# A change to a kernel

A Trainium2 kernel in Tile. Each change is traced through the code before it is run; then its result is given, and at the end why.

## The inputs

From the reference program:

~~~python
D_MODEL = 1024
BATCH = 1
SEQ = 512
DEPTH = 1
N_HEADS = 8
N_KV_HEADS = 2
HEAD_DIM = 64
GQA_GROUP = N_HEADS // N_KV_HEADS
ATTN_DIM = N_HEADS * HEAD_DIM
KV_DIM = N_KV_HEADS * HEAD_DIM
WINDOW = 128
ATTN_BLOCK = 128
ROT_DIM = HEAD_DIM // 4
ROPE_THETA = 500000.0
CONV_DIM = D_MODEL // 2
CONV_WIDTH = 3
SPLIT_SIZES = (ATTN_DIM, KV_DIM, KV_DIM, CONV_DIM, CONV_DIM, CONV_DIM, D_MODEL, D_MODEL)
PROJ_WIDTH = sum(SPLIT_SIZES)
SPLIT_POINTS = tuple(int(v) for v in np.cumsum(SPLIT_SIZES)[:-1])
N_GROUPS = 4
EXPERTS_PER_GROUP = 8
N_EXPERTS = N_GROUPS * EXPERTS_PER_GROUP
TOP_K = 2
D_FF_EXPERT = D_MODEL // 4
MOE_BLOCK = 128
NORM_EPS = 1e-6
MASK_VALUE = -1e30
DEPTH_2 = 2
ROPE_DIM = HEAD_DIM // 4
Q_BLOCK = 128
D_FF = 4 * D_MODEL
A_HEADS = 8
A_NOPE = HEAD_DIM - ROPE_DIM
A_KV_RANK = 256
IDX_HEADS = 8
IDX_DIM = 64
TOPK_MAX = 256
B_HEADS = 8
C_HEADS = 16
C_KV_GROUPS = 2
C_HPG = C_HEADS // C_KV_GROUPS
CMP_LEN = 32
CMP_STRIDE = 16
CMP_HIDDEN = 2 * HEAD_DIM
def setup_inputs(seed=0):
    out = dict(first_inputs(seed))
    for name, value in second_inputs(seed + 1).items():
        if name != "x":
            out[name + "_2"] = value
    return out
def setup_inputs(seed=0):
    import zlib
    import numpy as np
    out = dict(_drawn_inputs(seed))
    spreads = {}
    factors = {'q_norm_g': 6.533,
     'k_norm_g': 6.849,
     'attn_sink': 8.0,
     'b_router_group': 7.468,
     'b_router_expert': 4.617,
     'attn_norm_2': 3.842,
     'a_kv_norm_2': 8.0,
     'a_kidx_norm_2': 6.146,
     'c_b_gate_2': 18.426,
     'c_pe_k_2': 134.875,
     'c_pe_v_2': 188.552,
     'final_norm_2': 22.824,
     'mlp_norm_2': 4.717}
    for name, (base, spread) in spreads.items():
        noise = np.random.default_rng([zlib.crc32(name.encode()), seed]).standard_normal(out[name].shape)
        drawn = base * np.exp(spread * noise) if base else spread * noise
        out[name] = __import__('jax').numpy.asarray(drawn.astype(out[name].dtype))
    for name, factor in factors.items():
        out[name] = (out[name] * factor).astype(out[name].dtype)
    return out
~~~

## The kernel

This version passes the check below. Parts that the changes do not touch are left out, as marked.

~~~python
import math
from collections import deque
from contextlib import ExitStack, nullcontext
import numpy as np
import concourse.bass as bass
import concourse.tile as tile
from concourse import mybir
from concourse._compat import with_exitstack
from concourse.masks import make_identity
F32 = mybir.dt.float32
F32R = mybir.dt.float32r
BF = mybir.dt.bfloat16
I32 = mybir.dt.int32
AF = mybir.ActivationFunctionType
OP = mybir.AluOpType
AX = mybir.AxisListType
T = 512
NT = 4
D = 1024
EPS = 1e-6
NEG = -1e30
ROPE_THETA = 500000.0
CAP = 48
M = 64 + CAP
HM = 72
NE = 32
# ... lines 27 to 32 left out
def flat(ap):
    return ap.rearrange("p a b -> p (a b)")
def bc_rows(src, n, rep=128):
    return bass.AP(tensor=src.tensor, offset=src.offset, ap=[[0, rep], [1, n]])
class Weights:
# ... lines 38 to 45 left out
        self.look = 4
        self.cuts = 2
        self.engines = None
    def add(self, key, shape, parts, whole=False):
# ... lines 50 to 99 left out
    def ahead(self):
        cut, dma = self.cuts, self.look
        n, r, f = self.limit or len(self.units), self.reserve, self.k.freeq
        def ready():
            return sum(u[3] is not True for u in self.units[self.n_take:self.n_cut])
        while self.n_cut < n and ready() < cut and len(f) >= r + 2 + (self.n_cut == self.n_dma):
            self.split()
        r += 2 * max(0, cut - ready())
        while self.n_dma < min(self.n_take + dma, n) and len(f) >= r + 1:
            self.dma()
# ... lines 110 to 120 left out
class Kern:
    def __init__(self, ctx, tc, I, out, dbg):
# ... lines 123 to 125 left out
        self.cst = ep(tc.tile_pool(name="cst", bufs=1))
        self.big = ep(tc.tile_pool(name="big", bufs=1))
        self.wk = ep(tc.tile_pool(name="wk", bufs=2))
        self.psum = ep(tc.tile_pool(name="psum", bufs=1, space=bass.MemoryType.PSUM))
        self.dram = ep(tc.tile_pool(name="dram", bufs=1, space=bass.MemoryType.DRAM))
# ... lines 131 to 134 left out
        self.W = Weights(self)
# ... lines 136 to 148 left out
    def bank(self, shape=(128, 512), dtype=F32):
        i = self.freeb.popleft()
        t = self.psum.tile(list(shape), dtype, tag=f"b{i}", name="ps")
        self.tag[id(t)] = (i, t)
        return t
    def free(self, *bs):
        for b in bs:
            i, _ = self.tag.pop(id(b))
            self.freeb.append(i)
    def need(self, n):
        self.W.reserve = n
# ... lines 160 to 172 left out
    def mm3(self, ps, ah, al, bh, bl, first, last):
        mm = self.nc.tensor.matmul
        mm(ps, ah, bh, start=first, stop=False)
        mm(ps, ah, bl, start=False, stop=False)
        mm(ps, al, bh, start=False, stop=last)
# ... lines 178 to 181 left out
    def tm_gen(self, key, xT, nk, n, evac, nu=None):
        banks = [self.bank() for _ in range(NT)]
# ... lines 184 to 234 left out
    def fm(self, keys, xT, nf, evac, pump=0, mix=None):
        n = 0
        for full in self.fm_gen(keys, xT, nf, evac):
# ... lines 238 to 240 left out
            elif mix and n < 6 and full is not None:
                next(mix)
                n += 1
    def fm_gen(self, keys, xT, nf, evac):
# ... lines 245 to 247 left out
        banks = [self.bank() for f in range(n)]
        c = 0
        def part(f, c0, c1):
            hl, s, b = hls[f // nf], slice(f % nf * 128, f % nf * 128 + 128), banks[f]
# ... lines 252 to 255 left out
        if len(keys) > 1:
            c = T // 2
            for f in range(n):
                yield from part(f, 0, c)
        for f in range(n):
            yield from part(f, c, T)
            evac(f, banks[f])
            self.free(banks[f])
# ... lines 264 to 266 left out
    def transposes(self, srcs, rows, evac):
        b = self.bank()
        for i, s in enumerate(srcs):
            self.nc.tensor.transpose(b[0:rows, i * 128:(i + 1) * 128], s, self.idf)
# ... lines 271 to 278 left out
    def norm_scale(self, src):
        st = self.wk.tile([128, 4], F32, name="nst", bufs=4)
        junk = self.wk.tile([128, D], BF, name="junk", tag="a2", bufs=8)
        self.nc.scalar.activation(junk, src, AF.Square, accum_out=st[:, 0:1])
        self.rsqrt(st[:, 2:3], st[:, 0:1], D, st[:, 1:2], st[:, 3:4])
        return st[:, 2:3]
    def rsqrt(self, dst, ss, n, a, b):
        v = self.nc.vector
        v.tensor_scalar(a, ss, 1.0 / n, EPS, op0=OP.mult, op1=OP.add)
        v.tensor_scalar(dst.bitcast(I32), a.bitcast(I32), -0.5, 1597463007.0, op0=OP.mult, op1=OP.add)
        v.tensor_scalar(a, a, -0.5, None, op0=OP.mult)
        for _ in range(3):
# ... lines 291 to 296 left out
    def gain(self, src, queue=None):
        g = self.wk.tile([128, D], F32, name="gB", bufs=1)
        (queue or self.nc.gpsimd).dma_start(g, bc_rows(src, D))
        return g
    def norm_T(self, gB, pool=True):
# ... lines 302 to 304 left out
        def step(t):
            xn = self.wk.tile([128, D], F32, name="xn", tag="a4", bufs=3)
            self.norm_rows(self.xr(t), gB, xn, pool)
            self.split_T(t, xn, hs, ls)
        return [(hs[k // 4][:, k % 4, :], ls[k // 4][:, k % 4, :]) for k in range(8)], step
    def norm_halves(self, gB, use):
        nc, wk, D2 = self.nc, self.wk, D // 2
        held = {}
        def square(x, dst):
            junk = wk.tile([128, D], BF, name="junk", tag="a2", bufs=8)
            nc.scalar.activation(junk[:, 0:D2], x, AF.Square, accum_out=dst)
        def pre(t, h):
            s = slice(h * D2, (h + 1) * D2)
            xn = wk.tile([128, D], F32, name="xn", tag="a4", bufs=3)
            st = wk.tile([128, 4], F32, name="nst", bufs=4)
            held[t] = xn, st
            square(self.xr(t)[:, s], st[:, 0:1])
            nc.vector.tensor_scalar(st[:, 1:2], st[:, 0:1], -0.5 / D, -0.5 * EPS, op0=OP.mult, op1=OP.add)
            nc.vector.tensor_tensor(xn[:, s], self.xr(t)[:, s], gB[:, s], op=OP.mult)
        def post(t, h):
            s, o = slice(h * D2, (h + 1) * D2), slice((1 - h) * D2, (2 - h) * D2)
            xn, st = held.pop(t)
            v, x = nc.vector, self.xr(t)
            p, b, a, r = [st[:, i:i + 1] for i in range(4)]
            square(x[:, o], p)
            v.scalar_tensor_tensor(a, p, -0.5 / D, b, op0=OP.mult, op1=OP.add)
            v.tensor_scalar(r.bitcast(I32), a.bitcast(I32), -0.5, 519526879.0, op0=OP.mult, op1=OP.add)
# ... lines 332 to 335 left out
            nc.scalar.activation(xn[:, s], xn[:, s], AF.Copy, scale=r)
# ... lines 337 to 344 left out
    def split_T(self, t, src, hs, ls):
        nc = self.nc
        for half in range(len(hs)):
            b = self.bank()
            for i in range(4):
                k = half * 4 + i
                nc.tensor.transpose(b[:, i * 128:(i + 1) * 128], src[:, k * 128:(k + 1) * 128], self.idf)
            bv = b.rearrange("p (k t) -> p k t", k=4)
            s = slice(t * 128, (t + 1) * 128)
            nc.scalar.copy(hs[half][:, :, s], bv)
            nc.vector.tensor_tensor(ls[half][:, :, s], bv, hs[half][:, :, s].bitcast(F32), op=OP.subtract)
            self.free(b)
    def xr(self, t):
        return self.x[t // 2][:, t % 2]
    def get_x(self, src, queue=None):
        self.x = [self.q([128, 2, D], F32, "x") for _ in range(2)]
        for t in range(NT):
            (queue or self.nc.scalar).dma_start(self.xr(t), src[t * 128:(t + 1) * 128])
    def park_x(self):
        for t in range(NT):
            self.nc.scalar.dma_start(self.xd[t * 128:(t + 1) * 128], self.xr(t))
        self.put(*self.x)
    def park_row(self, t):
        self.nc.scalar.dma_start(self.xd[t * 128:(t + 1) * 128], self.xr(t))
# ... lines 369 to 375 stand in the diff
        for t in tiles:
            x = v[:, t]
            c = self.rt[:, t, None, 0:16].to_broadcast([128, nh, 16])
            s1 = self.rt[:, t, None, 16:24].to_broadcast([128, nh, 8])
            s2 = self.rt[:, t, None, 24:32].to_broadcast([128, nh, 8])
            a = self.wk.tile([128, nh, 16], F32, name="ropa", tag="a1", bufs=3)
            b = self.wk.tile([128, nh, 16], F32, name="ropb", tag="a1", bufs=3)
            nc.vector.tensor_mul(a[:, :, 0:8], x[:, :, 8:16], s1)
# ... lines 384 to 386 left out
    def head_norm(self, v, n, nh, gB, scale=None):
        nc = self.nc
        st = self.wk.tile([128, 4, NT * nh], F32, name="hst", bufs=1)
        for t in range(NT):
            sq = self.wk.tile([128, nh * n], F32, name="hsq", tag="a2", bufs=8)
            sv = sq.rearrange("p (h n) -> p h n", h=nh)
            nc.vector.tensor_mul(sv, v[:, t], v[:, t])
            nc.vector.tensor_reduce(st[:, 0, t * nh:(t + 1) * nh], sv, axis=AX.X, op=OP.add)
        self.rsqrt(st[:, 2], st[:, 0], n, st[:, 1], st[:, 3])
        if scale is not None:
            nc.vector.tensor_scalar(st[:, 2], st[:, 2], scale, None, op0=OP.mult)
        for t in range(NT):
            x = v[:, t]
            nc.vector.tensor_mul(x, x, st[:, 2, t * nh:(t + 1) * nh, None].to_broadcast([128, nh, n]))
            nc.vector.tensor_mul(x, x, gB[:, None, :].to_broadcast([128, nh, n]))
    def prep_q(self, v, heads, q1):
        nc = self.nc
        for i, h in enumerate(heads):
            src = self.wk.tile([128, NT, 128], F32, name="qsrc", tag="a2", bufs=8)
# ... lines 406 to 408 left out
            def evac(b):
                nc.scalar.copy(q1[:, i, :], b)
            self.transposes([src[:, t, :] for t in range(NT)], 128, evac)
    def prep_k(self, v, heads, k1, k2):
        nc = self.nc
        for i, h in enumerate(heads):
            src = self.wk.tile([128, NT, 2, 64], F32, name="qsrc", tag="a2", bufs=8)
            lo = self.wk.tile([128, NT, 2, 64], F32, name="ksrc", tag="a2", bufs=8)
            x = v[:, :, h, None, :].to_broadcast([128, NT, 2, 64])
            nc.vector.tensor_copy(src.bitcast(F32R), x)
            nc.vector.tensor_tensor(lo, x, src, op=OP.subtract)
            self.transposes([flat(src[:, t]) for t in range(NT)], 128,
                            lambda b: nc.scalar.copy(k1[:, i, :], b))
            self.transposes([flat(lo[:, t]) for t in range(NT)], 128,
                            lambda b: nc.vector.tensor_copy(k2[:, i, :], b))
    def attend(self, items, pump=1, tail=None):
        for k, _ in enumerate(self.attending(items)):
            if k % pump == 0:
                self.pump(1)
            if tail and k >= 3 * len(items):
                for _ in range(2):
                    next(tail, None)
    def attending(self, items, depth=4):
        nc, wk = self.nc, self.wk
# ... lines 433 to 441 left out
        def tiles(s, g):
            a, i = items[s]
            c = 0
            for t in a.sg[g]:
                k0, k1 = a.keys(t)
                n = (k1 - k0) * 128
                yield t, k0, k1, slice(c, c + n)
                c += n
        def scores(s, g):
            a, i = items[s]
            while a.q1 is None:
                self.pump(1)
            kv = a.kv(i)
            b = S[s, g] = self.bank()
            for t, k0, k1, c in tiles(s, g):
                ts, ks = slice(t * 128, (t + 1) * 128), slice(k0 * 128, k1 * 128)
                masks = a.masks(t)
                nc.tensor.matmul(b[:, c], a.q1[:, i, ts], a.k1[:, kv, ks], start=True, stop=False)
                q2 = a.q1 if a.q2 is None else a.q2
# ... lines 461 to 464 left out
        def peak(s, g):
# ... lines 466 to 468 left out
            for t, _, _, c in tiles(s, g):
                nm = sm[s][:, 0, t:t + 1]
                if a.sink is None:
                    nc.vector.tensor_reduce(nm, S[s, g][:, c], axis=AX.X, op=OP.max, negate=True)
                else:
                    nc.vector.tensor_reduce(nm, S[s, g][:, c], axis=AX.X, op=OP.max)
                    nc.vector.tensor_scalar(nm, nm, a.sink[:, i:i + 1], -1.0, op0=OP.max, op1=OP.mult)
        def exps(s, g):
            a, i = items[s]
            if g == 0:
                P[s] = wk.tile([128, 1280], F32, name="P", tag="a4", bufs=3)
            b, m = S.pop((s, g)), sm[s]
            for t, _, _, c in tiles(s, g):
                p = cols(a, t)
                nc.scalar.activation(P[s][:, p:p + c.stop - c.start], b[:, c], AF.Exp, bias=m[:, 0, t:t + 1],
                                     accum_out=m[:, 1, t:t + 1])
                if a.sink is not None:
                    nc.scalar.activation(m[:, 2, t:t + 1], a.sink[:, i:i + 1], AF.Exp, bias=m[:, 0, t:t + 1])
            self.free(b)
        def shares(s, g):
# ... lines 489 to 491 left out
            u = slice(min(u), max(u) + 1, max(1, max(u) - min(u)))
            if a.sink is not None:
                nc.vector.tensor_tensor(m[:, 1, u], m[:, 1, u], m[:, 2, u], op=OP.add)
            nc.vector.reciprocal(m[:, 3, u], m[:, 1, u])
            for t, _, _, c in tiles(s, g):
# ... lines 497 to 499 left out
                nc.gpsimd.tensor_scalar(x, x, r, 1.0 if a.gate is None else a.gate[:, t, i:i + 1],
                                        op0=OP.mult, op1=OP.mult)
        def turn(s, g):
            a, i = items[s]
            b, c = self.bank(), 0
# ... lines 505 to 509 left out
            for j in a.pg[g]:
                t0, t1 = a.queries(j)
                js.append((j, t0, t1, c))
                for t in range(t0, t1):
                    p = cols(a, t) + (j - a.keys(t)[0]) * 128
                    nc.tensor.transpose(b[:, c:c + 128], P[s][:, p:p + 128], self.idf)
# ... lines 516 to 623 left out
class Trunk(Kern):
    def plan(self):
        I, W = self.I, self.W
# ... lines 627 to 691 left out
        W = self.W
# ... lines 693 to 701 left out
    def consts(self):
        nc, I, c = self.nc, self.I, self.cst
        self.W.reserve = 13
        self.xd = self.dram.tile([T + CAP, D], F32, name="xd")
        self.hd = self.dram.tile([T, D], F32, name="hd")
# ... lines 707 to 710 left out
        self.idf = c.tile([128, 128], F32, name="idf")
# ... lines 712 to 722 left out
        self.before = tri("before", BF, 1.0, 0.0, 1, -1)
# ... lines 724 to 726 left out
        self.onesb = c.tile([128, 128], BF, name="onesb")
        nc.vector.memset(self.onesb, 1.0)
    def consts2(self):
# ... lines 730 to 743 left out
        self.br = c.tile([128, 36], F32, name="br")
        nc.gpsimd.dma_start(self.br[:, 0:4], bc_rows(I["b_router_group"], 4))
        nc.gpsimd.dma_start(self.br[:, 4:36], bc_rows(I["b_router_expert"], 32))
        self.wr = c.tile([128, 8, 36], F32, name="wr")
# ... lines 748 to 750 left out
        for i, (st, base) in enumerate(((1, 0), (T, -CAP))):
# ... lines 752 to 765 left out
        self.even = c.tile([128, 2], F32, name="even")
# ... lines 767 to 775 left out
    def mixer1(self):
# ... lines 777 to 783 left out
        kt_ = self.wk.tile([128, NT, 2, 64], F32, name="k", tag="a2", bufs=8)
        v, vv = self.q([128, NT, 2, 64], F32, "v"), self.q([128, NT, 1, 128], F32R, "vv")
        self.tm("q", xT, 4, 512, lambda t, b: nc.vector.tensor_copy(flat(qt[:, t]), b))
        def kv_evac(t, b):
            nc.vector.tensor_copy(kt_[:, t], b[:, 0:128].rearrange("p (h c) -> p h c", h=2))
            bv = b[:, 128:256].rearrange("p (h c) -> p h c", h=2)
            nc.scalar.copy(v[:, t], bv[:, 0:1].to_broadcast([128, 2, 64]))
            nc.scalar.copy(vv[:, t, :, 0:64], bv[:, 1:2])
# ... lines 792 to 796 left out
        def prep():
# ... lines 798 to 802 left out
            self.head_norm(qt, 64, 8, self.qg, scale=0.125)
# ... lines 804 to 808 left out
        self.bg.append(prep())
        ch, cl = self.q([128, 4, T], F32R, "cTh"), self.q([128, 4, T], F32R, "cTl")
        cu = self.q([128, 4, T], F32, "cu")
        self.W.reserve = 3
        cx, up = cu[:, 0:2], cu[:, 2:4]
        cw = self.wk.tile([4, T], F32, name="cwr", tag="a2", bufs=8)
# ... lines 815 to 817 left out
        b = self.bank()
        for f in range(4):
            nc.tensor.transpose(b[:, f * 4:f * 4 + 4], cw[:, f * 128:(f + 1) * 128], self.idf[0:4, 0:4])
        nc.vector.tensor_copy(flat(self.cw), b[:, 0:16])
        self.free(b)
        for u in range(2):
            self.fm(f"cx{u}", xT, 2, lambda f, b: nc.scalar.copy(cx[:, f], b), pump=1)
            self.fm(f"cc{u}", xT, 2, lambda f, b: nc.vector.tensor_mul(up[:, f], b, cx[:, f]), pump=1)
            def cb_evac(f, b):
                g = u * 2 + f
                cv = self.wk.tile([128, T], F32, name="cv", tag="a2", bufs=8)
                w = self.cw[:, g]
                nc.vector.tensor_scalar(cv, up[:, f], w[:, 1:2], w[:, 3:4], op0=OP.mult, op1=OP.add)
                for z, (d, x) in ((0, (slice(1, T), slice(0, T - 1))), (2, (slice(0, T - 1), slice(1, T)))):
# ... lines 832 to 834 left out
                nc.scalar.copy(ch[:, g], cv)
# ... lines 836 to 839 left out
        self.W.reserve = 7
# ... lines 841 to 852 left out
        self.bg.append(prep2())
# ... lines 854 to 856 left out
        def ga():
            sg[0].append(self.q([128, 4, T], F32, "sg"))
# ... lines 859 to 862 left out
        self.W.reserve = 5
        self.dump("attn", oh.bitcast(F32))
        next(ga0, None)
        for z in (0, 1, 1):
            sg[z].append(self.q([128, 4, T], F32, "sg"))
        g8 = self.wk.tile([8, 128], F32, name="g8", tag="a1", bufs=3)
        nc.gpsimd.dma_start(g8, self.I["norm2_g"].rearrange("o (k p) -> (o k) p", p=128))
        b = self.bank()
        nc.tensor.transpose(b[:, 0:8], g8, self.idf[0:8, 0:8])
        nc.vector.tensor_tensor(self.wr, self.wr, b[:, 0:8, None].to_broadcast([128, 8, 36]), op=OP.mult)
# ... lines 873 to 881 left out
        self.W.reserve = 6
# ... lines 883 to 886 left out
        for u in range(2):
            def ap_evac(f, b):
                nc.vector.tensor_mul(sg[0][u][:, f], b, sg[0][u][:, f])
            def cp_evac(f, b):
# ... lines 891 to 893 left out
                nc.scalar.copy(mh[u][:, f], s)
# ... lines 895 to 901 left out
        self.W.look, self.W.cuts = 16, 2
        banks = [[self.bank() for _ in range(2)] for _ in range(NT)]
        def part(hl, u, n, t):
            s = slice(t * 128, (t + 1) * 128)
            for k in range(4):
                self.mm3(banks[t][n], mh[u][:, k, s], ml[u][:, k, s], hl[0][:, k], hl[1][:, k], u + k == 0, u * k == 3)
        for n in range(2):
            hl = self.W.take(f"wo{n}/0")
            for t in range(NT):
                part(hl, 0, n, t)
            self.W.done(hl)
        self.put(mh[0], ml[0])
        self.route_begin()
        us = [self.W.take(f"wo{n}/1") for n in range(2)]
        self.W.cuts, self.W.look = 0, 11
        self.W.ahead()
# ... lines 918 to 959 stand in the diff
        self.pos = c.tile([128, NT, 2], F32, name="pos")
        self.key = c.tile([128, NT, 2], F32, name="key")
        self.gate = c.tile([128, NT, 2], F32, name="gate")
        self.gidx = c.tile([2 * CAP, NE // 2], I32, name="gidx")
        self.sidx = c.tile([2 * CAP, NE], I32, name="sidx")
# ... lines 965 to 1002 stand in the diff
        ps = slice(2 * p, 2 * p + 2)
        s = wk.tile([128, 10, 2], F32, name="rs", bufs=2)
        oh = wk.tile([128, 2, 4], F32, name="rw", bufs=2)
        top = wk.tile([128, 2, 8], F32, name="rt8", bufs=2)
        ix = wk.tile([128, 2, 8], mybir.dt.uint32, name="rix", bufs=2)
        ef = wk.tile([128, 2, 2], F32, name="ref", bufs=2)
        pr = wk.tile([128, 2, 2, NE], F32, name="rv", tag="a1", bufs=3)
        ER = wk.tile([128, 3, 2, 2 * NE], F32, name="rE", tag="a2", bufs=8)
        E, RI, RG = [ER[:, i].rearrange("p t (k e) -> p t k e", k=2) for i in range(3)]
        self.RI[p], self.RG[p] = RI, RG
        def bc(x, n):
            return x[:, :, None].to_broadcast([128, 2, n])
        G = L[:, :, 0:4]
        red(s[:, 0], G, axis=AX.X, op=OP.max)
        tt(oh, G, bc(s[:, 0], 4), op=OP.is_equal)
        stt(oh, oh, -1000.0, self.io8[:, None, 0:4].to_broadcast([128, 2, 4]), op0=OP.mult, op1=OP.add)
        red(s[:, 1], oh, axis=AX.X, op=OP.min)
        tt(oh, oh, bc(s[:, 1], 4), op=OP.not_equal)
        lm = pr[:, 0]
        stt(lm.rearrange("p t (g e) -> p t g e", g=4), oh[:, :, :, None].to_broadcast([128, 2, 4, 8]), NEG,
            L[:, :, 4:36].rearrange("p t (g e) -> p t g e", g=4), op0=OP.mult, op1=OP.add)
        for t in range(2):
            nc.vector.max(top[:, t], lm[:, t])
        for t in range(2):
            nc.vector.max_index(ix[:, t], top[:, t], lm[:, t])
        nc.vector.tensor_copy(ef, ix[:, :, 0:2])
# ... lines 1029 to 1036 stand in the diff
            nc.tensor.matmul(o, self.before, self.C[:, t], start=True, stop=t == 0)
            for y in range(t):
                nc.tensor.matmul(o, self.onesb, self.C[:, y], start=False, stop=y == t - 1)
        tt(RI, E, self.tok[:, ps, None, None].to_broadcast([128, 2, 2, NE]), op=OP.mult)
        pos = self.pos[:, ps]
        bv = b[:, 0:2 * NE].rearrange("p (t e) -> p t e", t=2)
        tt(pr, E, bv[:, :, None, :].to_broadcast([128, 2, 2, NE]), op=OP.mult)
        self.free(b)
        red(pos, pr, axis=AX.X, op=OP.add)
        P1 = self.P1[p] = wk.tile([128, 4, 2 * CAP], F32, name="P1", tag="a2", bufs=8)
        tt(P1, pos.rearrange("p t k -> p (t k)")[:, :, None].to_broadcast([128, 4, 2 * CAP]),
           flat(self.io64)[:, None, :].to_broadcast([128, 4, 2 * CAP]), op=OP.is_equal)
        def rest():
            tt(oh, G, bc(s[:, 0], 4), op=OP.subtract)
            tt(s[:, 2:4].rearrange("p k t -> p t k"), top[:, :, 0:2], top[:, :, 0:1].to_broadcast([128, 2, 2]),
# ... lines 1052 to 1054 left out
            red(s[:, 4], oh, axis=AX.X, op=OP.add)
            tt(s[:, 5], s[:, 2], s[:, 3], op=OP.add)
            tt(s[:, 5], s[:, 4], s[:, 5], op=OP.mult)
            nc.vector.reciprocal(s[:, 6], s[:, 5])
            for k in range(2):
                tt(self.gate[:, ps, k], s[:, 2 + k], s[:, 6], op=OP.mult)
            tt(RG, E, self.gate[:, ps, :, None].to_broadcast([128, 2, 2, NE]), op=OP.mult)
            tt(pr, E, self.io32[:, 1, None, None, :].to_broadcast([128, 2, 2, NE]), op=OP.mult)
            red(self.key[:, ps], pr, axis=AX.X, op=OP.add)
            tt(self.key[:, ps], self.key[:, ps], pos, op=OP.add)
# ... lines 1065 to 1084 stand in the diff
            for i in range(4):
                self.tabled = self.nc.tensor.matmul(b[0:2 * CAP, 0:NE], self.P1[p][:, i], R[p][:, i // 2, i % 2],
# ... lines 1087 to 1093 stand in the diff
    def moe(self):
        nc, c, wk = self.nc, self.cst, self.wk
        self.put(*self.x)
        XT = {}
        self.W.reserve = 5
        self.W.limit = [u[0] for u in self.W.units].index("bv/0")
        self.W.look, self.W.cuts = 16, 0
        self.W.ahead()
# ... lines 1102 to 1110 stand in the diff
                in_offset=bass.IndirectOffsetOnAxis(ap=self.gidx[:, p:p + 1], axis=0))
        def xt(p):
            xg = rows[:, p % 2]
            for half in range(2):
# ... lines 1115 to 1122 stand in the diff
                    bv = b[:, 0:8 * CAP].rearrange("p (k e c) -> p k e c", k=4, e=2)[:, :, e]
# ... lines 1124 to 1130 stand in the diff
        def mm2(b, x, h, lo, first, last):
            nc.tensor.matmul(b[0:M], x, h, start=first, stop=False)
            return nc.tensor.matmul(b[0:M], x, lo, start=False, stop=last)
        def both(dst, b):
            nc.scalar.copy(dst, b[64:M])
            nc.vector.tensor_tensor(dst, b[0:CAP], dst, op=OP.add)
        def up(e):
            self.W.look = max(3, int(17 - 1.2 * e))
            self.W.cuts = 2 if e < 8 else 1
            b = self.bank()
            for i in range(2):
                hl = self.W.take(f"gu{e}/{i}")
                x = XT.pop((e, i))
                for k in range(4):
                    ins = mm2(b.rearrange("p (w f) -> p w f", w=2), x[:, k], hl[0][:, :, k], hl[1][:, :, k], i + k == 0,
                              i + k == 4)
                if i == 0:
# ... lines 1148 to 1153 stand in the diff
            both(gu, b)
            self.free(b)
            nc.scalar.activation(sl, gu[:, 0:256], AF.Silu)
            nc.vector.scalar_tensor_tensor(hid[0:CAP], gu[:, 256:512], self.gsl[0:CAP, e:e + 1], sl, op0=OP.mult,
                                           op1=OP.mult)
            H[e] = hid
            self.W.done(hl)
            return ins
        def hidT(e):
            b = self.bank()
            hid = H[e]
            for i in range(2):
                nc.tensor.transpose(b[:, i * 128:(i + 1) * 128], hid[:, i * 128:(i + 1) * 128], self.idf)
            bv = b[:, 0:256].rearrange("p (k c) -> p k c", k=2)
            H[e] = hq = wk.tile([128, 2, HM], F32, name="hT", tag="a1", bufs=3)
            nc.scalar.copy(hq, bv[:, :, 0:HM])
            self.free(b)
        def down(e):
            hq = H.pop(e)
            w = self.W.take(f"dn{e}")
            y = wk.tile([CAP, D], F32, name="y", tag="a4", bufs=3)
            for n in range(2):
                b = self.bank()
                s = slice(n * 512, (n + 1) * 512)
                for k in range(2):
                    nc.tensor.matmul(b[0:HM], hq[:, k], w[0][:, k, s], start=k == 0, stop=k == 1)
                if n:
                    nc.scalar.copy(y[:, s], b[0:CAP])
                else:
                    nc.vector.tensor_copy(y[:, s], b[0:CAP])
                self.free(b)
            if e >= NE - 3:
                self.need(5)
            self.W.done(w)
            nc.gpsimd.indirect_dma_start(
# ... lines 1189 to 1194 stand in the diff
            self.W.ahead()
        b = self.bank()
        for t in range(NT):
# ... lines 1198 to 1215 stand in the diff
        hidT(NE - 1)
        down(NE - 1)
        self.put(rows)
        self.overflow()
        self.W.look, self.W.cuts = 4, 2
        xT, step = self.norm_T(self.gain(self.I["attn_norm_2"][0]), False)
        self.get_x(self.xd, nc.sync)
        for t in range(NT):
            step(t)
        self.put(*self.x)
        self.W.limit = [u[0] for u in self.W.units].index("bq0")
        return xT
    def overflow(self):
        nc, wk, tc, I = self.nc, self.wk, self.tc, self.I
        with tc.If(self.most > CAP):
            h2 = [self.q([128, 2, D], F32, "oh2") for _ in range(2)]
            for t in range(NT):
                nc.sync.dma_start(h2[t // 2][:, t % 2], self.hd[t * 128:(t + 1) * 128])
            gu = [self.q([128, 4, T], F32, "ogu") for _ in range(2)]
            dn = self.q([128, 2, D], F32, "odn")
            oh = self.q([128, NT, 3, 128], F32, "ooh")
            xg = self.q([128, 8 + NT, 128], F32, "oxg")
            xgT, gT = xg[:, 0:8], xg[:, 8:8 + NT]
            yq = self.q([128, 2, D], F32, "oy")
            y, hid, sl, hT = yq[:, 0], yq[:, 1, 0:256], yq[:, 1, 256:512], yq[:, 1, 512:768]
# ... lines 1241 to 1244 left out
            nc.vector.tensor_scalar(key[:, 1], self.pos, float(CAP), -1e6, op0=OP.is_lt, op1=OP.mult)
            nc.vector.tensor_tensor(key[:, 0], self.key, key[:, 1], op=OP.add)
            key = key[:, 0]
            with tc.For_i(0, NE, 1) as e:
                for i in range(2):
                    ks = slice(4 * i, 4 * i + 4)
# ... lines 1251 to 1254 left out
                for blk in range(4):
# ... lines 1256 to 1264 left out
                    for half in range(2):
                        b = self.bank()
                        for i in range(4):
                            c = (half * 4 + i) * 128
                            for t in range(NT):
                                nc.tensor.matmul(b[:, i * 128:(i + 1) * 128], h2[t // 2][:, t % 2, c:c + 128],
                                                 oh[:, t, 2], start=t == 0, stop=t == NT - 1)
                        nc.vector.tensor_copy(flat(xgT[:, half * 4:half * 4 + 4]), b)
                        self.free(b)
                    b = self.bank()
# ... lines 1275 to 1279 left out
                    b = self.bank()
                    for i in range(2):
                        nc.tensor.transpose(b[:, i * 128:(i + 1) * 128], hid[:, i * 128:(i + 1) * 128], self.idf)
                    nc.vector.tensor_copy(hT, b[:, 0:256])
                    self.free(b)
                    for n in range(2):
                        s = slice(n * 512, (n + 1) * 512)
                        b = self.bank()
                        for k in range(2):
                            nc.tensor.matmul(b, hT[:, k * 128:(k + 1) * 128], dn[:, k, s], start=k == 0, stop=k == 1)
                        nc.vector.tensor_copy(y[:, s], b)
                        self.free(b)
                    self.transposes([oh[:, t, 0] for t in range(NT)], 128,
                                    lambda b: nc.vector.tensor_copy(flat(gT), b))
                    for t in range(NT):
                        z = wk.tile([128, D], F32, name="oz", tag="a4", bufs=3)
                        for n in range(2):
                            s = slice(n * 512, (n + 1) * 512)
                            b = self.bank()
# ... lines 1299 to 1302 left out
            self.put(*gu, dn, oh, xg, yq, *h2)
    def mlp(self, l, xT):
        nc, wk = self.nc, self.wk
        sub, add = OP.subtract, OP.add
        H = T // 2
        for c in range(4):
            B2, S31, S24 = [[self.q([128, 4, T], F32R, f"hT{i}") for i in "hl"] for _ in range(3)]
            A11 = [wk.tile([128, 4, H], F32R, name="a11", tag="a4", bufs=3) for _ in "hl"]
            z = {}
            def split(dst, k, x):
                nc.scalar.copy(dst[0][:, k], x)
                nc.vector.tensor_tensor(dst[1][:, k], x, dst[0][:, k].bitcast(F32), op=sub)
            def evac(g, b):
                k = g // 2
                r = wk.tile([128, T], F32, name="relu", tag="a2", bufs=8)
                s = z[g % 2] = wk.tile([128, T], F32, name="cv", tag="a2", bufs=8)
# ... lines 1319 to 1321 left out
                if g % 2 == 0:
                    split(A11, k, s[:, 0:H])
                    z["y"] = y = wk.tile([128, T], F32, name="cv", tag="a2", bufs=8)
# ... lines 1325 to 1330 left out
                w = wk.tile([128, T], F32, name="cv", tag="a2", bufs=8)
# ... lines 1332 to 1344 left out
            lo, hi = slice(0, H), slice(H, T)
# ... lines 1346 to 1349 left out
            banks = {}
            order = self.late if c == 3 else self.order
            def product(o, i, hl):
                at, th, n = home[o]
                new = (at, i) not in banks
                if new:
                    banks[at, i] = self.bank()
                b, (a, cols) = banks[at, i], left[o]
                s = slice(cols.start + i * 128, cols.start + (i + 1) * 128)
                for k in range(4):
                    mm = nc.tensor.matmul
# ... lines 1361 to 1406 left out
        nc, wk = self.nc, self.wk
        self.need(12)
        self.W.engines = (nc.vector, nc.vector)
# ... lines 1410 to 1467 left out
        self.W.limit = None
# ... lines 1469 to 1539 left out
        self.W.look = 3
# ... lines 1541 to 1560 left out
        self.W.look = 2
# ... lines 1562 to 1605 left out
        self.W.look = 4
        self.put(*qk, av, avv, sc_q)
        self.W.engines = None
# ... lines 1609 to 1611 left out
        for _ in abo:
# ... lines 1613 to 1618 left out
        nc, wk = self.nc, self.wk
# ... lines 1620 to 1627 left out
        nc, wk = self.nc, self.wk
        pt, w1t, _ = w
# ... lines 1630 to 1666 left out
    def mixer3(self, xT):
        nc, wk, I = self.nc, self.wk, self.I
# ... lines 1669 to 1750 left out
        def cmp(z):
# ... lines 1752 to 1766 left out
            st = wk.tile([128, 3, NT * 4], F32, name="cst", bufs=2)
# ... lines 1768 to 1833 left out
        self.W.cuts = 1
# ... lines 1835 to 1878 left out
        for k, _ in enumerate(steps):
# ... lines 1880 to 1887 left out
        for _ in co:
# ... lines 1889 to 1940 left out
~~~

## The check

Each version is built for the chip and then run in the instruction-level simulator with its race detector on. The run must end, and the outputs must be finite and agree with the reference within bounds. A version can fail by a data race, a semaphore race, a deadlock, NaN or inf, wrong values, a read of memory that it has not written, or a refusal by the build. The simulator fills memory that was never written with NaN and refuses most reads of bytes that still belong to an earlier tile. Tile gives a tile its slot at its first write; tiles of one tag take their slots in the order in which the code first writes them, while other ready work may be reordered; a deadlock over slots is found when the kernel is built.

## Change 1, to the kernel above

~~~diff
--- before.py
+++ after.py
@@ -369,7 +369,7 @@
     def add_x(self, n):
         def evac(t, b):
             xs = self.xr(t)[:, n * 512:(n + 1) * 512]
-            self.nc.vector.tensor_tensor(xs, b, xs, op=OP.add)
+            return self.nc.vector.tensor_tensor(xs, b, xs, op=OP.add)
         return evac
     def rope(self, v, nh, tiles=range(NT)):
         nc = self.nc
@@ -918,42 +918,46 @@
         for t in range(NT):
             for n in range(2):
                 part(us[n], 1, n, t)
-                self.add_x(n)(t, banks[t][n])
+                with self.after(self.hold if t == NT - 1 and n else None):
+                    self.added = self.add_x(n)(t, banks[t][n])
                 self.free(banks[t][n])
-                if t == NT - 1 and n == 0:
-                    self.route_step(t - 1)
+                if t == NT - 1:
+                    if n == 0:
+                        self.route_step(t - 1)
                     with self.tc.high_priority(400):
-                        self.route_half(t)
+                        self.route_half(t, n)
             if 0 < t < NT - 1:
                 self.route_step(t - 1)
         self.put(mh[1], ml[1])
         for hl in us:
             self.W.done(hl)
-        self.route_step(NT - 1)
+        with self.tc.high_priority(400):
+            self.route(1, self.L)
+            self.tables()
         self.dump("x1", self.x)
-    def logits(self, x, b):
-        nc, wk = self.nc, self.wk
-        for half in range(2):
-            hT = wk.tile([128, 4, 128], F32, name="hT", tag="a2", bufs=8)
-            bt = self.bank()
-            for i in range(4):
-                k = half * 4 + i
-                nc.tensor.transpose(bt[:, i * 128:(i + 1) * 128], x[:, k * 128:(k + 1) * 128], self.idf)
-            (nc.scalar.copy if half else nc.vector.tensor_copy)(flat(hT), bt)
-            self.free(bt)
-            for i in range(4):
-                k = half * 4 + i
-                mm = nc.tensor.matmul(b, hT[:, i], self.wr[:, k], start=k == 0, stop=k == 7)
-            yield mm
+    def logits(self, x, b, half, ins=None):
+        nc = self.nc
+        hT = self.wk.tile([128, 4, 128], F32, name="hT", tag="a2", bufs=8)
+        bt = self.bank()
+        for i in range(4):
+            k = half * 4 + i
+            nc.tensor.transpose(bt[:, i * 128:(i + 1) * 128], x[:, k * 128:(k + 1) * 128], self.idf)
+        with self.after(ins):
+            nc.scalar.copy(flat(hT), bt)
+        self.free(bt)
+        for i in range(4):
+            k = half * 4 + i
+            mm = nc.tensor.matmul(b, hT[:, i], self.wr[:, k], start=k == 0, stop=k == 7)
+        return mm
+    def after(self, ins):
+        return nullcontext() if ins is None else self.tc.issue_after(ins.ins)
     def warm(self, n, ins):
-        nc = self.nc
         b = self.bank()
-        with self.tc.issue_after(ins.ins):
+        with self.after(ins):
             for _ in range(n):
-                ins = nc.tensor.matmul(b, self.onesb, self.onesb[:, None, :].to_broadcast([128, 4, 128]),
-                                       start=True, stop=True)
+                self.nc.tensor.matmul(b, self.onesb, self.onesb[:, None, :].to_broadcast([128, 4, 128]),
+                                      start=True, stop=True)
         self.free(b)
-        return ins
     def route_begin(self):
         c = self.cst
         self.C = c.tile([128, NT, NE], BF, name="C")
@@ -965,38 +969,63 @@
         self.gsl = c.tile([2 * CAP, NE], F32, name="gsl")
         self.gB2 = self.gain(self.I["norm2_g"])
         self.P1, self.RI, self.rests, self.RG = {}, {}, [], {}
-        self.half = []
     def route_step(self, t):
         with self.tc.high_priority(400):
             self.route_tile(t)
-    def route_half(self, t):
-        i = t % 2
-        if i == 0:
-            self.lb = self.bank()
-            self.L = self.wk.tile([128, 2, 36], F32, name="rL", bufs=2)
-        self.half.append(self.logits(self.xr(t), self.lb[:, i * 36:(i + 1) * 36]))
-        next(self.half[0])
+    def routed_rows(self, t):
+        h = self.wk.tile([128, D], F32, name="h2", tag="a4", bufs=3)
+        return h, [y.rearrange(f, k=8) for y, f in ((h, "p (k q) -> p q k"), (self.xr(t), "p (q k) -> p q k"),
+                                                    (self.gB2, "p (q k) -> p q k"))]
+    def route_rows(self, t, h, r):
+        self.nc.scalar.activation(h, h, AF.Copy, scale=r)
+        self.nc.scalar.dma_start(self.hd[t * 128:(t + 1) * 128], h)
+        self.park_row(t)
     def route_tile(self, t):
         nc, wk = self.nc, self.wk
         i = t % 2
-        if not self.half:
-            self.route_half(t)
-        x, o = self.xr(t), self.lb[:, i * 36:(i + 1) * 36]
-        self.logged = next(self.half.pop())
+        if i == 0:
+            self.L = wk.tile([128, 2, 36], F32, name="rL", bufs=2)
+        x, b = self.xr(t), self.bank()
+        o = b[:, 0:36]
+        h, (hk, xk, gk) = self.routed_rows(t)
+        self.hold = nc.vector.tensor_tensor(hk, xk, gk, op=OP.mult)
+        for half in range(2):
+            self.logits(x, o, half)
         r = self.norm_scale(x)
-        nc.vector.scalar_tensor_tensor(self.L[:, i], o, r, self.br, op0=OP.mult, op1=OP.add)
-        h = wk.tile([128, D], F32, name="h2", tag="a4", bufs=3)
-        hk, xk, gk = h.rearrange("p (k q) -> p q k", k=8), x.rearrange("p (q k) -> p q k", k=8), self.gB2.rearrange(
-            "p (q k) -> p q k", k=8)
-        nc.vector.tensor_tensor(hk, xk, gk, op=OP.mult)
-        nc.scalar.activation(h, h, AF.Copy, scale=r)
-        nc.scalar.dma_start(self.hd[t * 128:(t + 1) * 128], h)
-        self.park_row(t)
+        rL = nc.vector.scalar_tensor_tensor(self.L[:, i], o, r, self.br, op0=OP.mult, op1=OP.add)
+        if t == NT - 2:
+            self.rL = rL
+        self.free(b)
+        self.route_rows(t, h, r)
         if i == 1:
-            self.free(self.lb)
             self.route(t // 2, self.L)
-        if t == NT - 1:
-            self.tables()
+    def route_half(self, t, n):
+        nc, wk, v, D2 = self.nc, self.wk, self.nc.vector, D // 2
+        if n == 0:
+            self.part = self.bank(), self.routed_rows(t), wk.tile([128, 4], F32, name="nst", bufs=4)
+        b, (h, (hk, xk, gk)), st = self.part
+        x, o, q, s = self.xr(t), b[:, 0:36], slice(n * 64, n * 64 + 64), slice(n * D2, (n + 1) * D2)
+        with self.after(self.added):
+            m = v.tensor_tensor(hk[:, q], xk[:, q], gk[:, q], op=OP.mult)
+        if n == 0:
+            with self.after(self.rL), self.after(self.hold):
+                self.hold = v.tensor_scalar(st[:, 3:4], st[:, 3:4], 0.0, None, op0=OP.mult) if 0 else m
+        junk = wk.tile([128, D], BF, name="junk", tag="a2", bufs=8)
+        sq = nc.scalar.activation(junk[:, 0:D2], x[:, s], AF.Square, accum_out=st[:, n:n + 1])
+        self.logged = self.logits(x, o, n, sq if n else None)
+        if n == 0:
+            return
+        p0, p, a, r = [st[:, i:i + 1] for i in range(4)]
+        with self.after(m):
+            v.tensor_scalar(a, p0, EPS * D, p, op0=OP.add, op1=OP.add)
+            v.tensor_scalar(a, a, -0.5 / D, None, op0=OP.mult)
+            v.tensor_scalar(r.bitcast(I32), a.bitcast(I32), -0.5, 519526879.0, op0=OP.mult, op1=OP.add)
+            for _ in range(3):
+                v.scalar_tensor_tensor(p, r, a, r, op0=OP.mult, op1=OP.mult)
+                v.scalar_tensor_tensor(r, p, 1.5, r, op0=OP.add, op1=OP.mult)
+            v.scalar_tensor_tensor(self.L[:, t % 2], o, r, self.br, op0=OP.mult, op1=OP.add)
+        self.free(b)
+        self.route_rows(t, h, r)
     def route(self, p, L):
         nc, wk = self.nc, self.wk
         tt, red, stt = nc.vector.tensor_tensor, nc.vector.tensor_reduce, nc.vector.scalar_tensor_tensor
@@ -1029,8 +1058,6 @@
         tt(E, ef[:, :, :, None].to_broadcast([128, 2, 2, NE]),
            self.io32[:, 0, None, None, :].to_broadcast([128, 2, 2, NE]), op=OP.is_equal)
         tt(self.C[:, ps], E[:, :, 0], E[:, :, 1], op=OP.add)
-        if p:
-            self.warm(8, self.logged)
         b = self.bank()
         for i in range(2):
             t, o = 2 * p + i, b[:, i * NE:(i + 1) * NE]
@@ -1065,20 +1092,21 @@
         self.rests.append(rest)
     def tables(self):
         nc = self.nc
-        with self.tc.issue_after(self.logged.ins):
-            b = self.table(self.RI)
-        self.warm(20, self.tabled)
+        b = self.table(self.RI)
+        self.warm(24, self.tabled)
         x = self.wk.tile([2 * CAP, 2, NE], F32, name="tmp", tag="a1", bufs=3)
         u, v = x[:, 0], x[:, 1]
         stt = nc.vector.scalar_tensor_tensor
         nc.vector.tensor_scalar(u, b[0:2 * CAP, 0:NE], 0.0, self.spare[0:2 * CAP, 0:1], op0=OP.is_equal, op1=OP.mult)
         stt(v, u, -1.0, b[0:2 * CAP, 0:NE], op0=OP.add, op1=OP.add)
         nc.vector.tensor_scalar(u[:, 0:NE:2], v[:, 0:NE:2], self.even[0:2 * CAP, 0:1], None, op0=OP.mult)
-        stt(self.gidx, v[:, 1:NE:2], self.even[0:2 * CAP, 1:2], u[:, 0:NE:2], op0=OP.mult, op1=OP.add)
-        self.routed = nc.vector.tensor_copy(self.sidx, v)
+        self.placed = stt(self.gidx, v[:, 1:NE:2], self.even[0:2 * CAP, 1:2], u[:, 0:NE:2], op0=OP.mult, op1=OP.add)
+        with self.after(self.placed):
+            self.routed = nc.vector.tensor_copy(self.sidx, v)
         self.free(b)
         for f in self.rests:
-            f()
+            with self.after(self.routed):
+                f()
     def table(self, R):
         b = self.bank()
         for p in range(2):
@@ -1087,7 +1115,7 @@
                                                     start=p == 0 and i == 0, stop=p == 1 and i == 3)
         return b
     def gates(self, ins):
-        with self.tc.issue_after(ins.ins):
+        with self.after(ins):
             b = self.table(self.RG)
         self.nc.scalar.copy(self.gsl, b[0:2 * CAP, 0:NE])
         self.free(b)
@@ -1102,9 +1130,6 @@
         rows = self.q([2 * CAP, 2, D], F32, "xg")
         self.W.reserve = 0
         self.W.look, self.W.cuts = 16, 2
-        with self.tc.issue_after(self.routed.ins):
-            self.W.ahead()
-        self.W.look, self.W.cuts = 17, 2
         def load(p):
             nc.gpsimd.indirect_dma_start(
                 out=rows[:, p % 2], out_offset=None, in_=self.hd[:, :], bounds_check=T - 1, oob_is_err=False,
@@ -1115,8 +1140,8 @@
                 b = self.bank()
                 for i in range(4):
                     k = half * 4 + i
-                    ins = nc.tensor.transpose(b[:, i * 2 * CAP:(i + 1) * 2 * CAP], xg[:, k * 128:(k + 1) * 128],
-                                              self.idf[0:2 * CAP, 0:2 * CAP])
+                    nc.tensor.transpose(b[:, i * 2 * CAP:(i + 1) * 2 * CAP], xg[:, k * 128:(k + 1) * 128],
+                                        self.idf[0:2 * CAP, 0:2 * CAP])
                 for e in range(2):
                     x = XT[2 * p + e, half] = wk.tile([128, 4, M], F32R, name="xgT", tag="a2", bufs=8)
                     nc.gpsimd.memset(x[:, :, CAP:64].bitcast(F32), 0.0)
@@ -1124,7 +1149,6 @@
                     nc.scalar.copy(x[:, :, 0:CAP], bv)
                     nc.vector.tensor_tensor(x[:, :, 64:M], bv, x[:, :, 0:CAP].bitcast(F32), op=OP.subtract)
                 self.free(b)
-            return ins
         H = {}
         hid0 = c.tile([128, 256], F32, name="hid")
         nc.gpsimd.memset(hid0, 0.0)
@@ -1148,6 +1172,8 @@
                     self.W.done(hl)
                     if e > 0:
                         hidT(e - 1)
+            if e == 0:
+                self.gates(ins)
             gu = wk.tile([CAP, 512], F32, name="gu", tag="a2", bufs=8)
             hid = hid0
             sl = wk.tile([CAP, 256], F32, name="sl", tag="a1", bufs=3)
@@ -1189,6 +1215,13 @@
                 out=self.xd[:, :], in_=y, in_offset=None, compute_op=OP.add,
                 out_offset=bass.IndirectOffsetOnAxis(ap=self.sidx[0:CAP, e:e + 1], axis=0))
         load(0)
+        flag = wk.tile([128, 1], F32, name="flag", bufs=1)
+        nc.gpsimd.memset(flag, 0.0)
+        with self.after(self.routed):
+            lit = nc.vector.tensor_scalar(flag, flag, 1.0, None, op0=OP.add)
+        with self.after(lit):
+            self.W.ahead()
+        self.W.look, self.W.cuts = 17, 2
         load(1)
         mark = nc.sync.dma_start(self.scr, self.gidx[0:1, 0:1])
         with self.tc.issue_after(mark.ins), self.tc.issue_after(self.routed.ins):
@@ -1198,18 +1231,19 @@
             nc.tensor.matmul(b[0:1, 0:NE], self.onesb[:, 0:1], self.C[:, t], start=t == 0, stop=t == NT - 1)
         mf = wk.tile([1, 1], F32, name="ovf", bufs=1)
         mi = wk.tile([1, 1], I32, name="ovi", bufs=1)
-        nc.vector.tensor_reduce(mf, b[0:1, 0:NE], axis=AX.X, op=OP.max)
-        nc.vector.tensor_copy(mi, mf)
+        with self.after(self.routed):
+            nc.vector.tensor_reduce(mf, b[0:1, 0:NE], axis=AX.X, op=OP.max)
+            nc.vector.tensor_copy(mi, mf)
         self.free(b)
         self.most = nc.values_load(mi[0:1, 0:1], min_val=0, max_val=T)
-        self.gates(xt(0))
+        xt(0)
         load(2)
         for e in range(NE):
             ins = up(e)
             if e > 0:
                 down(e - 1)
             if e % 2 == 0 and e + 2 < NE:
-                with nullcontext() if e else self.tc.issue_after(ins.ins):
+                with self.after(None if e else ins):
                     xt(e // 2 + 1)
                 if e // 2 + 3 < NE // 2:
                     load(e // 2 + 3)
~~~

### Trace

1. The hunks, in order.
- `add_x`: `evac` returns its instruction.
- Tail of `mixer1`: the last add is queued after `self.hold`; `route_half(t, n)` runs for both n at t = 3; `route(1, self.L)` and `tables()` are called directly. `logits` becomes a plain function per half, with both copies on ScalarE. New helper `after`.
- `route_begin` drops `self.half`. New `routed_rows`, `route_rows`. `route_tile` takes its own bank per tile. `route_half` is rewritten: tags "a4", "nst", "a2", one bank held over two calls, an inline rsqrt.
- `route`: `warm(8)` removed.
- `tables`: `warm(24)`, new ordering edges around `gidx`, `sidx`, `rests`.
- `gates`: uses `after`.
- `moe`: the first `W.ahead()` moves below `load(0)`; `xt` returns nothing.
- `up`: `gates(ins)` at e = 0.
- New tile `flag`; `mf`, `mi` ordered after `self.routed`; `xt(0)` without `gates`.

2. Call order and names. t=0: two adds. t=1: adds, `route_tile(0)` (new `L`, `hold`). t=2: adds, `route_tile(1)`, then `route(0, L)`. t=3, n=0: add, `route_tile(2)` (new `L`, `hold`, `rL`), `route_half(3, 0)`, where `hold` becomes `m` since the `if 0` arm is never evaluated. t=3, n=1: add after `hold`, `route_half(3, 1)`, then `route(1, L)`. `route` runs once for each p: `route_tile(3)` is no longer called. `L[:, 0]` comes from `route_tile(2)`, `L[:, 1]` from `route_half(3, 1)`. Every name is set before use.

3. PSUM banks. The eight banks are all taken by `banks[t][n]`; call them 0 to 7 as 2t+n. Do the `popleft` calls ever find the queue empty?
- After t=1: free [0,1,2,3]. `route_tile(0)`: b=0, bt=1, bt=2; free [3,1,2,0].
- After t=2: [3,1,2,0,4,5]. `route_tile(1)`: b=3, bt=1, 2; `route(0)` takes and returns 0; free [4,5,1,2,3,0].
- t=3, n=0 adds 6. `route_tile(2)`: b=4, bt=5, 1; free [2,3,0,6,5,1,4]. `route_half(3,0)` holds 2, bt=3.
- n=1 adds 7; bt=0; bank 2 is freed at the end.
The queue never empties. Bank 2 takes k=0..3 (`start=k == 0`), then k=4..7 (`stop=k == 7`); between them the only matmuls go to banks 7 and 0. The Trainium skill, "PSUM — Partial Sum Buffer", states that a first matmul clears written-bits only in its own bank, so the open group survives.

4. Which columns does `route_half` read? `xk` is `"p (q k) -> p q k"` with k=8, so column = 8q + k. For n=0, q = 0..63 covers columns 0..511, exactly the slice that `add_x(0)` updated. For n=1, q = 64..127 covers 512..1023. `x[:, s]` and the transposes k = 4n..4n+3 cover the same half. `hk` has column 128k + q; the two calls together write q = 0..127 for all k, so `h` is complete before `route_rows` scales it. No stale or unwritten column is read.

5. The inline rsqrt. `st[:, 0]` and `st[:, 1]` are written by the two `accum_out` squares. `a = (p0 + EPS*D) + p`, then times `-0.5 / D`, which equals -0.5·(mean + EPS), the value `post` forms in `norm_halves`. The seed constant: the bits of a are read as I32, bits(m) − 2^23 − 2^31 = bits(m) − 2155872256; times −0.5 adds 1077936128; 1597463007 − 1077936128 = 519526879, the constant used. The Newton step is p = r·a·r, r = (p + 1.5)·r, correct. `p` is read by the first `tensor_scalar` before the loop overwrites it, and `a`, `r` are written before they are read. Legality: `tensor_scalar(a, p0, EPS * D, p, ...)` has an fp32 immediate and one fp32 pointer scalar; the Trainium skill, "DVE: scalar operands, raw-bit mode, write accounting and state across instructions", gives immediates as fp32 and asks for matching dtypes only between two pointer scalars. The write of `L` has one PSUM tensor input, `o`. Sound.

6. Can the new edges close a cycle? Each edge points to an instruction written earlier. VectorE chain at t=3: add(3,0) → m0 → add(3,1) → m1 → rsqrt → `L`. ScalarE: the `hT` copy of half 1 follows `sq`, which needs add(3,1) only. The empty nested `with` traces no instruction. In `tables` and `moe`, the targets `placed`, `routed`, `lit` and `ins` all precede what follows them. A cycle would need a slot, examined next.

7. Tag "a4", three slots. First writes in code order: h(0), h(1), h(2), h(3). h(3) needs a slot at m0 and can take that of h(0), released after its scale and its DMA to `hd`. Those depend on `norm_scale(xr(0))`, written earlier and independent of m0. h(2) is first written by `hold`, earlier than m0 in code. Does h(2) or h(3) block anything that frees it? h(3) is freed after `route_rows(3)`, which needs r, `h` itself and `xr(3)`. Tag "nst", four slots: st(0), st(1), st(2), st(3), four at most. Tag "a2", eight slots: `ER` and `P1` of p=0 stay live until `tables` and `gates`; `hT` and `junk` come and go. No starvation here.

8. `gates` moves into `up(0)`, which lengthens the lives of `P1[0]`, `P1[1]` and both `ER` tiles: four "a2" slots. `xt(0)` adds XT(0,0), XT(1,0), XT(0,1), XT(1,1): eight in all, full. Before the change `gates(xt(0))` already held the same eight at `xt(0)`. Now the release comes later: does anything before `gates` need a ninth? The matmuls of `up(0)` read XT(0,0), XT(0,1) and weight halves; `gu` is written after them, when XT(0,0) and XT(0,1) are released. The table matmuls need only `P1`, `RG` and a bank. `W.take` and `split` are left out; `ahead` counts `self.k.freeq`, a separate free list from the "a2" tag. On the printed lines the matmuls of `up(0)` finish, two slots free, `gates` frees four more, and `xt(1)` follows. The suspicion does not become a deadlock.

9. `gsl` is written in `gates` at e=0, printed before `self.gsl[0:CAP, e:e + 1]` is read in the same `up(0)`. `ins` there is the last matmul of i=1, a TensorE instruction like the table matmuls. Banks in `up(0)`: `b` plus one for the table, freed in `gates`. `RG` is written by the `rests`, traced in `tables` earlier. Ordered by data dependences.

10. Removed blocks. `warm(8)` and the `issue_after(self.logged.ins)` carried queue order only; `table(self.RI)` still depends on `P1` and `RI` by data. The first `W.ahead()` moves past `load(0)`, which reads `gidx` and `hd` and no weights; reserve 0, look 16, cuts 2 are unchanged when it runs. `flag` is set by GpSimd in SBUF, then read by VectorE: written first, a few bytes of growth. `mf`, `mi` are queued after `routed`, which does not depend on them.

11. Weighing. No fault is certain on any schedule. The arithmetic, the column halves and the bank sequence close. The riskiest new item is the "a2" tag standing at eight of eight until `up(0)`; it is closed by `self.gates(ins)` and the release of XT(0,·) coming before `gu = wk.tile(...)` is written. The residual risk is a slot deadlock through unprinted lines, or a builder refusal. The forecast is a pass.

Verdict before the run: it passes the check (chance of passing: 77 in 100).

### Result

The version passed the check.

## Why change 1 passed

A near version read memory that it had not written, or went out of bounds:

~~~text
RuntimeError: Attempt to read data for sbuf tensor gsl_2668 (id: 230) accessed memory that's uninitialized
~~~

From that version to this one:

~~~diff
--- before.py
+++ after.py
@@ -1173,4 +1173,6 @@
                     if e > 0:
                         hidT(e - 1)
+            if e == 0:
+                self.gates(ins)
             gu = wk.tile([CAP, 512], F32, name="gu", tag="a2", bufs=8)
             hid = hid0
@@ -1241,6 +1243,4 @@
             if e > 0:
                 down(e - 1)
-            else:
-                self.gates(ins)
             if e % 2 == 0 and e + 2 < NE:
                 with self.after(None if e else ins):
~~~

The place most easily broken is the first write of `gsl`. Its only printed writer is `self.nc.scalar.copy(self.gsl, b[0:2 * CAP, 0:NE])` in `gates`. Its first reader is the `scalar_tensor_tensor` in `up(0)` that takes `self.gsl[0:CAP, e:e + 1]` as a pointer scalar. Tile draws a read-after-write edge only from a write that the code traces before the read, so `gates` has to be called ahead of that line.

The kernel before the change did this with `self.gates(xt(0))`, ahead of the expert loop. This version does it with `if e == 0: self.gates(ins)` inside `up`, after the matmuls and before `gu` is written.

The near version called `self.gates(ins)` in the `else` of `if e > 0`, after `up(0)` had returned. The read of `gsl[0:48, 0:1]` then had no earlier writer, which matches the message: `gsl_2668` read while uninitialized. The message names the tensor and not the instruction; the two versions differ only in whether `gates` stands before or after the tail of `up(0)`, and this is the one printed read of `gsl` in that tail. The rule comes from the order of the code and the message, not from a skill page. On a chip that read would likely scale expert 0 by stale bytes (not run).

The earlier call also closes over slots: the eight "a2" tiles live at `xt(0)` start to free once the matmuls of `up(0)` finish, and the build found no deadlock.

The trace in hindsight. Steps 1 and 10 name the wrong call: the first `W.ahead()` of `moe`, under `self.W.look, self.W.cuts = 16, 0`, stays where it is, and the one that moves below `load(0)` is the second. Step 9 decided it: `gsl` is written in `gates` at e=0, before the read in the same `up(0)`, the order that the near version lost. Step 11 ranked the full "a2" tag above this access as the riskiest item; the near version's run shows the `gsl` order was the live risk.

The bank sequences of step 3, the seed 519526879 of step 5 and the count of eight in step 8 recount correctly. Step 8 rested on the left-out `W.take` and `split`; step 5 rested on printed lines, the Newton loop of `route_half` and the value `a` of `post`. The result settles both doubts of step 11: no slot deadlock, no refusal by the build.

To carry over. When a change moves the call that fills a tile (here `gates` filling `gsl`) into or around a loop, find the first read of that tile on trip 0 and check that the write is traced before it in code order; then count the pool slots that the later call keeps live.
